# A change to a kernel

A Trainium2 kernel in raw Bass. Each change is traced through the code before it is run; then its result is given, and at the end why.

## The inputs

From the reference program:

~~~python
D_MODEL = 1024
BATCH = 1
SEQ = 512
DEPTH = 1
HEAD_DIM = 64
N_HEADS_TOTAL = D_MODEL // HEAD_DIM
A_HEADS = N_HEADS_TOTAL // 4
B_HEADS = 3 * N_HEADS_TOTAL // 8
C_HEADS = N_HEADS_TOTAL - A_HEADS - B_HEADS
C_KV_HEADS = 2
C_GROUP = C_HEADS // C_KV_HEADS
A_QK_DIM = HEAD_DIM // 2
A_V_DIM = HEAD_DIM
MOBA_BLOCK = 256
MOBA_TOPK = 3
MOBA_QCHUNK = 32
WINDOW = 128
DENSE_QBLOCK = 128
ALIBI_MAX = 8.0
A_Q_W = A_HEADS * 2 * A_QK_DIM
A_K_W = A_HEADS * 2 * A_QK_DIM
A_V_W = A_HEADS * A_V_DIM
B_W = B_HEADS * HEAD_DIM
C_Q_W = C_HEADS * HEAD_DIM
C_KV_W = C_KV_HEADS * HEAD_DIM
IN_WIDTH = A_Q_W + A_K_W + A_V_W + 3 * B_W + C_Q_W + 2 * C_KV_W
MIX_WIDTH = A_V_W + B_W + C_Q_W
PEER_HEADS = 8
PEER_NKEYS = 128
PEER_N = PEER_NKEYS * PEER_NKEYS
PEER_TOPK = 16
PEER_QDIM = 256
PEER_CHUNK = 128
N_MOD = 6
EPS = 1e-6
kernel_name = "hymba_diff_moba_swa_peer_adaln"
_drawn_inputs = setup_inputs
def setup_inputs(seed: int = 0) -> dict:
    key = jax.random.key(seed)
    ks = jax.random.split(key, 20)
    f32 = jnp.float32
    D = D_MODEL
    def nrm(k, shape, scale):
        return jax.random.normal(k, shape, f32) * scale
    return {
        "x": nrm(ks[0], (BATCH, SEQ, D), 1.0),
        "c": nrm(ks[1], (BATCH, D), 1.0),
        "norm1_g": 1.0 + nrm(ks[2], (DEPTH, D), 0.02),
        "norm2_g": 1.0 + nrm(ks[3], (DEPTH, D), 0.02),
        "w_ada": nrm(ks[4], (DEPTH, D, N_MOD * D), 0.5 * D ** -0.5),
        "b_ada": nrm(ks[5], (DEPTH, N_MOD * D), 0.02),
        "w_in": nrm(ks[6], (DEPTH, D, IN_WIDTH), D ** -0.5),
        "w_out": nrm(ks[7], (DEPTH, MIX_WIDTH, D), MIX_WIDTH ** -0.5),
        "lam_q1": nrm(ks[8], (DEPTH, A_QK_DIM), 0.1),
        "lam_k1": nrm(ks[9], (DEPTH, A_QK_DIM), 0.1),
        "lam_q2": nrm(ks[10], (DEPTH, A_QK_DIM), 0.1),
        "lam_k2": nrm(ks[11], (DEPTH, A_QK_DIM), 0.1),
        "subln_g": 1.0 + nrm(ks[12], (DEPTH, A_V_DIM), 0.02),
        "sinks": nrm(ks[13], (DEPTH, C_HEADS), 0.5),
        "peer_wq": nrm(ks[14], (DEPTH, D, PEER_HEADS * PEER_QDIM), D ** -0.5),
        "peer_keys": nrm(ks[15], (DEPTH, PEER_HEADS, 2, PEER_NKEYS, PEER_QDIM // 2), (PEER_QDIM // 2) ** -0.5),
        "peer_u": nrm(ks[16], (DEPTH, PEER_N, D), D ** -0.5),
        "peer_v": nrm(ks[17], (DEPTH, PEER_N, D), (PEER_HEADS * PEER_TOPK) ** -0.5),
        "final_g": 1.0 + nrm(ks[18], (D,), 0.02),
    }
def setup_inputs(seed=0):
    import zlib
    import numpy as np
    out = dict(_drawn_inputs(seed))
    spreads = {}
    factors = {'norm1_g': 8.0,
     'norm2_g': 8.0,
     'b_ada': 3.997,
     'lam_q1': 64.0,
     'lam_k1': 64.0,
     'lam_q2': 6.187,
     'lam_k2': 8.0,
     'subln_g': 8.0,
     'sinks': 64.0,
     'peer_wq': 3.691,
     'peer_keys': 3.719,
     'peer_u': 4.102,
     'peer_v': 3.717,
     'final_g': 8.142}
    for name, (base, spread) in spreads.items():
        noise = np.random.default_rng([zlib.crc32(name.encode()), seed]).standard_normal(out[name].shape)
        drawn = base * np.exp(spread * noise) if base else spread * noise
        out[name] = __import__('jax').numpy.asarray(drawn.astype(out[name].dtype))
    for name, factor in factors.items():
        out[name] = (out[name] * factor).astype(out[name].dtype)
    return out
~~~

## The kernel

This version passes the check below. Parts that the changes do not touch are left out, as marked.

~~~python
import numpy as np
import concourse.bass as bass
from concourse import mybir
from contextlib import ExitStack
P = 128
D, S = 1024, 512
KD = D // P
NT = S // P
HD = 64
NA, NB, NCH = 4, 6, 6
CG = NCH // 2
NHEADS = NA + NB + NCH
QK_TILES, V_COLS = 14, 768
IN_TILES = QK_TILES + V_COLS // P
PH, TOPK, NKEYS = 8, 16, 128
NCHUNK = NKEYS
GT = 1
# ... lines 18 to 20 left out
AHEAD = 8
SPILL = 40
EARLY = SPILL + AHEAD
MAIN = NCHUNK - SPILL
EPS = 1e-6
# ... lines 26 to 41 left out
def peer_block_kernel(nc, x, c_col, norm1_col, w_ada, b_ada, w_in, w_out, lam_vecs, subln_row, sinks_row,
                      norm2_row, wq, keys_t, peer_u, peer_v, u_t, final_row, out):
# ... lines 44 to 46 left out
    with ctx:
        def sb(name, shape, dt=f32):
            return ctx.enter_context(nc.sbuf_tensor(name, shape, dt))
        def sem(name):
            return ctx.enter_context(nc.semaphore(name))
# ... lines 52 to 55 left out
        x_sb = at("x_sb", 0, [P, NT, D])
        h2 = at("h2", 16, [P, NT, D])
        hT = at("hT", 32, [P, KD, S])
        ring_w = at("ring_w", 48, [P, 8, D])
        ring_a = at("ring_a", 80, [P, 8, D])
        qkT = at("qkT", 112, [P, QK_TILES, S])
        keys = at("keys", 140, [P, 2 * PH, NKEYS])
        a2_row = at("a2_row", 148, [P, D])
        sh2_row = at("sh2_row", 152, [P, D])
        v_sb = at("v_sb", 156, [P, NT, V_COLS])
        g1_row = at("g1_row", 168, [P, D])
        g2_row = at("g2_row", 172, [P, D])
        mod_acc = at("mod_acc", 176, [P, 2, 512])
        o_sb = at("o_sb", 180, [P, D])
        pT = at("pT", 104, [P, 2, S])
        oT = [at("oT0", 108, [P, 4, P]), at("oT1", 110, [P, 4, P])]
        a_act = at("a_act", 20, [P, AHEAD, DT])
        y0 = at("y0", 32, [P, D])
        g_in = at("g_in", 36, [P, 2, DT // GB, 4, GB])
        cols = at("cols", 36, [P, 3, DT])
        v_raw = at("v_raw", 48, [P, 2, D])
        h_hi = at("h_hi", 56, [P, KD, DT], f32r)
        h_lo = at("h_lo", 68, [P, KD, DT], f32r)
        u_raw = at("u_raw", 80, [P, 2, D])
        u_hi = at("u_hi", 88, [P, 2, D], f32r)
        u_lo = at("u_lo", 96, [P, 2, D], f32r)
        v_hi = at("v_hi", 112, [P, 2, D], f32r)
        v_lo = at("v_lo", 120, [P, 2, D], f32r)
# ... lines 84 to 89 left out
        rows = [at(f"row{j}", k, [P, D]) for j, k in enumerate((104, 108, 140, 144, 148, 152, 156, 160,
                                                                     136, 164, 168, 176))]
        fin_row = at("fin_row", 80, [P, D])
# ... lines 93 to 109 left out
        ss = sb("ss", [P, 3 * NT])
        rstd = sb("rstd", [P, 3 * NT])
# ... lines 112 to 119 left out
        si = sb("si", [P, NT, PH, 2, TOPK], u32)
        topp = sb("topp", [P, NT, PH, TOPK], u32)
        rep = mod_acc[:, 0, :]
        cand = mod_acc[:, 1, :].rearrange("p (h a b) -> p h a b", a=TOPK, b=TOPK)
        side_u = sb("side_u", [P, 2, PH * TOPK], u32)
        eidx = sb("eidx", [P, PH * TOPK], u32)
        gate = sb("gate", [P, NT, PH * TOPK])
        gsum = sb("gsum", [P, PH])
        iota16 = sb("iota16", [P, TOPK])
# ... lines 129 to 133 left out
        late = v_sb[:, :, :].rearrange("p t c -> p (t c)")
        sv = late[:, 0:1024].rearrange("p (t h s k) -> p t h s k", t=NT, h=PH, s=2)
        topv = late[:, 1024:1536].rearrange("p (t h k) -> p t h k", t=NT, h=PH)
        sif = late[:, 1536:1792].rearrange("p (h s k) -> p h s k", h=PH, s=2)
        side_f = late[:, 1792:2048].rearrange("p (s k) -> p s k", s=2)
        key_f = late[:, 2048:3072].rearrange("p (t s k) -> p t s k", t=NT, s=2)
# ... lines 140 to 144 left out
        sc = qkT[:, 0:8, :]
        qT = qkT[:, 8:11, :]
        bank = {n: ctx.enter_context(nc.psum_tensor("bank_" + n, [P, 512], f32))
                for n in ("S0", "S1", "S2", "T0", "T1", "O0", "O1", "G")}
        full = {n: sem("full_" + n) for n in bank}
        free = {n: sem("free_" + n) for n in bank}
        turn = {}
        fillings = dict.fromkeys(bank, 0)
        s_x, s_out = sem("x_loaded"), sem("out_stored")
        s_c, s_n1, s_lam, s_small = sem("c_loaded"), sem("norm1_loaded"), sem("lam_loaded"), sem("rows_loaded")
        s_ada = [sem("ada_loaded0"), sem("ada_loaded1")]
        s_win = [sem(f"w_loaded{j}") for j in range(8)]
        s_wout, s_keys, s_fin = sem("w_out_loaded"), sem("keys_loaded"), sem("final_loaded")
# ... lines 158 to 174 stand in the diff
        s_dot, s_dgelu, s_wgt, s_acc = sem("row_dots"), sem("row_gelus"), sem("row_weights"), sem("row_sums")
        s_hhi, s_hlo = sem("h_hi_ready"), sem("h_lo_ready")
        s_u, s_v = [sem("u_loaded0"), sem("u_loaded1")], [sem("v_loaded0"), sem("v_loaded1")]
        s_uhi, s_ulo, s_vhi, s_vlo = sem("u_hi_ready"), sem("u_lo_ready"), sem("v_hi_ready"), sem("v_lo_ready")
        s_a, s_gelu, s_pw, s_whi, s_w = sem("a_done"), sem("gelu_done"), sem("w_product"), sem("w_hi"), sem("w_ready")
        s_yv = sem("v_product_done")
        s_g = [sem("gates_loaded0"), sem("gates_loaded1")]
# ... lines 182 to 188 stand in the diff
        def after(eng, s, n):
            if isinstance(n, int) and n < 1:
                return
            eng.wait_ge(s, n)
        def within(i, last=NCHUNK - 1):
            return not isinstance(i, int) or i <= last
        def chunk_loop(eng, body, turns=((0, 1), (1, 9), (9, 10), (10, 11), (11, 12), (12, 15), (15, 16))):
            for first, end in turns:
                late = first * AHEAD >= MAIN
                if end - first == 1:
                    for c in range(AHEAD):
                        body(first * AHEAD + c, c, late, rows_of(first, c))
                else:
                    with eng.Fori(first, end) as t:
                        for c in range(AHEAD):
                            body(t * AHEAD + c, c, late, [] if late else rows_of(t, c))
        def place_of(n, g):
            return n % RING if isinstance(n, int) else g % RING
        def rows_of(t, c):
            first = (NCHUNK - EARLY) // AHEAD
            if not isinstance(t, int) or t < first:
                return [(12 * t + g, g) for g in range(12 * c // AHEAD, 12 * (c + 1) // AHEAD)]
            if t < first + 2:
                return [(12 * first + 4 * (t - first) + g, g) for g in range(4 * c // AHEAD, 4 * (c + 1) // AHEAD)]
            return []
        def chunk_of(m, late):
            if isinstance(m, int):
                late = m >= MAIN
            return m - MAIN if late else m + SPILL
        def over(i, c, n):
            return i // n if isinstance(i, int) else (i - c) // n + c // n
# ... lines 220 to 238 left out
        def done(eng, ins, s):
            tally[s.name] = tally.get(s.name, 0) + 1
            ins.then_inc(s, 1)
            eng.wait_ge(s, tally[s.name])
# ... lines 243 to 254 left out
        def _(pe):
# ... lines 256 to 266 left out
            for n in range(4):
                pe.wait_ge(s_accd, n + 1)
                for m in range(4):
                    at = n * 4 + m
                    pe.matmul(mcols[:, at:at + 1], mod_acc[:, n % 2, m * P:m * P + P], ones[:, 0:1],
# ... lines 272 to 283 left out
            def mod_row(n):
                ps = take("G", ("row", n))
                pe.wait_ge(s_accd, n + 1)
                pe.matmul(ps[:, :], ones[:, :], mod_acc[:, n % 2, :], start=True, stop=False)
# ... lines 288 to 337 left out
            def pv(J):
# ... lines 339 to 350 left out
                mm.then_inc(full[b] if j % 8 == 7 else s_pv, 1)
            def out_proj(i):
                for half in range(2):
                    b = f"T{half}"
                    ps = take(b, ("oT", i, half))
                    pe.wait_ge(s_o, i + 1)
# ... lines 357 to 381 left out
            pe.wait_ge(s_h2, NT)
# ... lines 383 to 389 left out
            def key_scores(e):
# ... lines 391 to 397 left out
                if e % 4 != 3:
                    mm.then_inc(s_qTu, 1)
# ... lines 400 to 414 left out
            def a_chunk(i, c, part=range(KD)):
# ... lines 416 to 418 left out
                if part[0] == 0:
                    after(pe, s_gelu, i - 1)
                    pe.wait_ge(s_uhi, i + 1)
                    pe.wait_ge(s_ulo, i + 1)
# ... lines 423 to 455 left out
            emptied(("cols", NT - GT - 1))
            pe.wait_ge(s_gt, DT // 4)
            def v_chunk(i, c):
# ... lines 459 to 461 left out
                first, last = isinstance(i, int) and i == 0, isinstance(i, int) and i == NCHUNK - 1
                for t in range(NT - GT):
                    tt = slice(t * P, t * P + P)
                    for n, (w, v) in enumerate(((w_hi, v_hi), (w_hi, v_lo), (w_lo, v_hi))):
                        for half in range(2):
                            mm = pe.matmul(y_bank[t][half][:, :], w[:, q, tt], v[:, q, half * 512:half * 512 + 512],
                                           start=(first and n == 0), stop=(last and n == 2))
                mm.then_inc(s_yv, 1)
            def both(m, c, late, _):
                v_chunk(m, c)
                if not late and not (isinstance(m, int) and m + EARLY >= NCHUNK):
                    a_chunk(m + EARLY, c)
            chunk_loop(pe, both, ((0, 1), (1, 10), (10, 11), (11, 15), (15, 16)))
# ... lines 475 to 488 left out
        def pv_done(eng, J):
# ... lines 490 to 492 left out
            else:
                eng.wait_ge(s_pv, J + 1 - (J + 1) // 8)
# ... lines 495 to 499 left out
        def _(sp):
            def ada(n):
                s, b = ADA_HALVES[n]
                if n >= 2:
                    sp.wait_ge(s_accd, n - 1)
                    half_used(sp, n - 2)
                dst = ring_a[:, 4 * (n % 2):4 * (n % 2) + 4, :].rearrange("p a b -> p (a b)")
                at = s * D + b * 512
                sp.dma_start(dst.rearrange("p (k c) -> p k c", k=KD),
                             w_ada[:, at:at + 512].rearrange("(k p) c -> p k c", p=P)).then_inc(s_ada[n % 2], 16)
                sp.dma_start(b_half[0:1, n % 2, :], b_ada[0:1, at:at + 512]).then_inc(s_ada[n % 2], 16)
            def win(e):
                if e >= 8:
                    b, n = turn[("qk", e - 8)]
                    sp.wait_ge(full[b], n)
                sp.dma_start(ring_w[:, e % 8, :], w_in[e]).then_inc(s_win[e % 8], 16)
            sp.dma_start(x_sb[:, :, :], x[0].rearrange("(t p) d -> p t d", p=P)).then_inc(s_x, 16)
# ... lines 517 to 526 left out
            for i in (2, 3):
                b, n = turn[("v", 2, i)]
                sp.wait_ge(full[b], n)
            sp.dma_start(w_outs[:, :, :], w_out.rearrange("(k p) d -> p k d", p=P)).then_inc(s_wout, 16)
            sp.dma_start(keys[:, :, :], keys_t).then_inc(s_keys, 16)
            sp.wait_ge(s_accd, 12)
            for e in range(2 * PH):
                if e >= 6:
                    b, n = turn[("q", e - 6)]
                    sp.wait_ge(full[b], n)
                sp.dma_start(ring_a[:, e % 6, :], wq[e]).then_inc(s_wq[e % 6], 16)
            def load_u(i, c):
                if within(i):
                    after(sp, s_ulo, i - 1)
                    sp.dma_start(u_raw[:, c % 2, :], u_t[bass.ds(i, 1)].rearrange("o p d -> p (o d)"))\
                      .then_inc(s_u[c % 2], 16)
            def load_v(m, c, late):
                if within(m):
                    after(sp, s_vlo, m - 1)
                    sp.dma_start(v_raw[:, c % 2, :], peer_v[bass.ds(chunk_of(m, late) * P, P), :])\
                      .then_inc(s_v[c % 2], 16)
            def load_g(q, parity, late):
                if within(q, NCHUNK // 4 - 1):
                    after(sp, s_pw, 4 * (q - 1))
                    sp.dma_start(g_in[:, parity, :, :, :].rearrange("p b i t -> p b (i t)"),
                                 gates[:, :, bass.ds(chunk_of(4 * q, late), 4), :].rearrange("b p i t -> p b (i t)"))\
                      .then_inc(s_g[parity], 16)
                    if late or (isinstance(q, int) and 4 * q >= MAIN):
                        sp.dma_start(a_act[:, 4 * parity:4 * parity + 4, :],
                                     spill[bass.ds(q * 4 - MAIN, 4)].rearrange("i p t -> p i t"))\
                          .then_inc(s_al[parity], 16)
            for e in (13, 14, 15):
                b, n = turn[("q", e)]
                sp.wait_ge(full[b], n)
            load_u(0, 0)
            load_u(1, 1)
            with sp.Fori(1, EARLY // 2 + 1) as two:
                load_u(2 * two, 0)
                load_u(2 * two + 1, 1)
            for parity in range(2):
                sp.wait_ge(s_gst[parity], 16 * (DT // GB // 2))
            sp.wait_ge(s_idx, NT)
            for q in range(2):
# ... lines 570 to 583 stand in the diff
            sp.wait_ge(s_out, 16 * NT)
        @block.gpsimd
        def _(pool):
            pool.memset(ident[:, :], 0.0).then_inc(s_const, 1)
            pool.memset(ones[:, :], 1.0).then_inc(s_const, 1)
            pool.iota(ndist[:, :], [[1, S]], base=-(S - P), channel_multiplier=-1,
                      allow_small_or_imprecise_dtypes=True).then_inc(s_const, 1)
            pool.iota(iota16[:, :], [[1, TOPK]], base=0, channel_multiplier=0,
                      allow_small_or_imprecise_dtypes=True).then_inc(s_const, 1)
            pool.iota(iota_k[:, :], [[1, NKEYS]], base=0, channel_multiplier=0,
                      allow_small_or_imprecise_dtypes=True).then_inc(s_const, 1)
            pool.wait_ge(s_const, 5)
            pool.affine_select(out=ident[:, :], in_=ident[:, :], compare_op=ALU.not_equal, fill=1.0, base=0,
                               pattern=[[-1, P]], channel_multiplier=1).then_inc(s_const, 1)
# ... lines 598 to 602 left out
            for k in range(KD):
                emptied(pool, ("h2T", k))
                pool.wait_ge(s_hhi, k + 1)
                pool.tensor_tensor(h_lo[:, k, :], hT[:, k, GT * P:S], h_hi[:, k, :].bitcast(f32), ALU.subtract)\
                    .then_inc(s_hlo, 1)
            def split_u(i, c):
# ... lines 609 to 611 left out
                pool.tensor_tensor(u_lo[:, c % 2, :], u_raw[:, c % 2, :], u_hi[:, c % 2, :].bitcast(f32),
                                   ALU.subtract).then_inc(s_ulo, 1)
            split_u(0, 0)
            for tile in range(NT - GT):
                chunks_before(pool, BEFORE[tile], lambda i, c: split_u(i + 1, c + 1))
                gate_blocks(pool, tile, lambda tb, parity, i, slot: split_u(i + 1, parity + 1))
            def gather(n, c):
# ... lines 619 to 621 left out
                if not isinstance(n, int) or n >= RING:
                    pool.wait_ge(s_dot, n + 1 - RING)
                    pool.sem_inc(s_clear, 1)
                    pool.wait_ge(s_acc, n + 1 - RING)
# ... lines 626 to 629 left out
                for table, slot in ((peer_u, 2 * place), (peer_v, 2 * place + 1)):
                    pool.indirect_dma_start(rows[slot][:, :], None, table[:, :],
# ... lines 632 to 638 left out
            def split_and_gather(m, c, late, numbers):
                for n, g in numbers:
                    gather(n + RING - 2, g + RING - 2)
                if not late:
                    split_u(m + EARLY + 1, c + 1)
            chunk_loop(pool, split_and_gather)
        @block.scalar
        def _(act):
            act.dma_start(c_in[:, :], c_col).then_inc(s_c, 16)
            act.dma_start(n1_col[:, :], norm1_col).then_inc(s_n1, 16)
            act.dma_start(lam_in[:, :, :].rearrange("p a b -> p (a b)"), lam_vecs.partition_broadcast(P))\
               .then_inc(s_lam, 16)
            act.dma_start(subln[:, :], subln_row.partition_broadcast(P)).then_inc(s_small, 16)
            act.dma_start(sinks[:, :], sinks_row.partition_broadcast(P)).then_inc(s_small, 16)
            act.dma_start(a2_row[:, :], norm2_row.partition_broadcast(P)).then_inc(s_small, 16)
            act.wait_ge(s_c, 16)
            act.activation(c_tmp[:, :], c_in[:, :], ACT.Exp, scale=-1.0).then_inc(s_ce, 1)
# ... lines 656 to 658 left out
            for i in range(NT):
                act.activation(xn[:, i, :], x_sb[:, i, :], ACT.Square, accum_out=ss[:, i:i + 1]).then_inc(s_ss, 1)
            act.wait_ge(s_ms, 1)
            act.activation(rstd[:, 0:NT], ss[:, 0:NT], ACT.Sqrt).then_inc(s_std, 1)
            emptied(act, "mod_cols")
            for k in range(KD):
                ps = taken(act, ("xT", k))
                act.activation(hT[:, k, :], ps[:, :], ACT.Identity, scale=a1_col[:, k:k + 1],
# ... lines 667 to 670 left out
            def exps(J):
                i, j = JOBS[J]
                kind, maps, scale, _, _, c, _ = plan[j]
                n = len(key_tiles(i, j)) * P
                for m in range(first_map[J], first_map[J] + len(maps)):
                    act.wait_ge(s_nm, m + 1)
                    act.activation(Sb[:, m % 8, 0:n], Sb[:, m % 8, 0:n], ACT.Exp, scale=scale,
                                   bias=nmax[:, m:m + 1], accum_out=den[:, m:m + 1]).then_inc(s_exp, 1)
# ... lines 679 to 682 left out
            def take_pT(J):
                n = len(key_tiles(*JOBS[J])) * P
                ps = taken(act, ("pT", J))
                if J >= 2:
                    pv_done(act, J - 2)
                act.activation(pT[:, J % 2, 0:n], ps[:, 0:n], ACT.Copy).then_inc(freeing(("pT", J)), 1)
            act.wait_ge(s_accd, 12)
            for J in range(N + 7):
# ... lines 691 to 694 left out
                if J >= 3 and (J - 3) % NHEADS == NHEADS - 1:
                    i = (J - 3) // NHEADS
                    act.wait_ge(s_sso, i + 1)
                    act.activation(sso[:, i, :, 1], sso[:, i, :, 0], ACT.Sqrt).then_inc(s_so, 1)
                if J >= 7 and (J - 7) % NHEADS == NHEADS - 1:
                    i = (J - 7) // NHEADS
                    act.wait_ge(s_ms, 2 + i)
                    act.activation(rstd[:, NT + i:NT + i + 1], ss[:, NT + i:NT + i + 1], ACT.Sqrt).then_inc(s_std, 1)
                if J >= 6 and (J - 6) % NHEADS == NHEADS - 1:
                    i = (J - 6) // NHEADS
                    for half in range(2):
                        ps = taken(act, ("oT", i, half))
                        if i >= 1 and half == 0:
                            taken(act, ("y", i - 1, 1))
                        act.activation(oT[half][:, :, :], ps[:, :].rearrange("p (a b) -> p a b", b=P),
                                       ACT.Copy).then_inc(freeing(("oT", i, half)), 1)
            for k in range(KD):
# ... lines 712 to 715 left out
                act.activation(h_hi[:, k, :], hT[:, k, GT * P:S], ACT.Copy).then_inc(s_hhi, 1)
            def take_scores(g):
                for i in range(NT):
                    ps = taken(act, ("sc", g, i))
                    n = g * NT + i
                    if n >= 8:
                        act.wait_ge(s_scu, n - 7)
                    act.activation(sc[:, n % 8, :], ps[:, :], ACT.Copy).then_inc(freeing(("sc", g, i)), 1)
            for e in range(2 * PH):
                ps = taken(act, ("q", e))
                if e >= 3:
                    last = e - 3
                    if last % 4 == 3:
                        taken(act, ("sc", last // 4, NT - 1))
                    else:
                        act.wait_ge(s_qTu, last + 1 - (last + 1) // 4)
# ... lines 732 to 741 left out
            def v_high(i, c):
# ... lines 743 to 745 left out
                act.wait_ge(s_v[c % 2], 16 * (over(i, c, 2) + 1))
# ... lines 747 to 759 left out
            def early(i, c):
                u_high(i + 1, c + 1)
                if isinstance(i, int) and i >= SPILL:
# ... lines 763 to 766 left out
            def exp_gates(n):
                tile = (n + GT) % NT
# ... lines 769 to 772 left out
            for tile in range(NT - GT):
# ... lines 774 to 791 left out
                    else:
                        gelu(i, slot, parity)
                gate_blocks(act, tile, take_gates)
            for parity in range(2):
                act.wait_ge(s_gst[parity], 16 * (DT // GB // 2))
            v_high(0, 0)
            def parts(m, c, late, numbers):
                v_high(m + 1, c + 1)
                for n, g in numbers:
                    act.wait_ge(s_dot, n + 1)
                    after(act, s_wgt, n - 1)
                    act.activation(act_g[:, g % 2:g % 2 + 1], dots[:, g % 2:g % 2 + 1], ACT.Gelu).then_inc(s_dgelu, 1)
                if not late:
                    u_high(m + EARLY + 1, c + 1)
# ... lines 806 to 814 stand in the diff
                return ap.to_broadcast(shape)
            dve.wait_ge(s_ce, 1)
            done(dve, dve.tensor_scalar(c_tmp[:, :], c_tmp[:, :], 1.0, None, ALU.add), s_dv)
            done(dve, dve.reciprocal(c_tmp[:, :], c_tmp[:, :]), s_dv)
            done(dve, dve.tensor_tensor(c_silu[:, :], c_in[:, :], c_tmp[:, :], ALU.mult), s_dv)
            dve.wait_ge(s_lam, 16)
            done(dve, dve.tensor_tensor(lam_prod[:, :, :], lam_in[:, 0:4:2, :], lam_in[:, 1:4:2, :], ALU.mult), s_dv)
            dve.tensor_reduce(lam_s[:, 0:2], lam_prod[:, :, :], AX, ALU.add).then_inc(s_lp, 1)
            dve.wait_ge(s_le, 1)
            done(dve, dve.tensor_tensor(lam_s[:, 4:5], lam_s[:, 3:4], lam_s[:, 2:3], ALU.subtract), s_dv)
            done(dve, dve.tensor_scalar(lam_s[:, 5:6], lam_s[:, 4:5], -LAM_INIT, None, ALU.add), s_dv)
            dve.wait_ge(s_small, 48)
            done(dve, dve.tensor_scalar(subln[:, :], subln[:, :], 1.0 - LAM_INIT, None, ALU.mult), s_dv)
            done(dve, dve.tensor_scalar(nsinks[:, :], sinks[:, :], -1.0, None, ALU.mult), s_dv)
            dve.wait_ge(s_ss, NT)
            dve.tensor_scalar(ss[:, 0:NT], ss[:, 0:NT], 1.0 / D, EPS, ALU.mult, ALU.add).then_inc(s_ms, 1)
            dve.wait_ge(s_std, 1)
            done(dve, dve.reciprocal(rstd[:, 0:NT], rstd[:, 0:NT]), s_dv)
            for i in range(NT):
                dve.tensor_scalar(xn[:, i, :], x_sb[:, i, :], rstd[:, i:i + 1], None, ALU.mult).then_inc(s_xn, 1)
            def mod_half(n):
                acc = mod_acc[:, n % 2, :]
# ... lines 837 to 841 left out
                done(dve, dve.tensor_scalar(acc, w[:, 0, :], c_silu[:, 0:1], None, ALU.mult), s_dv)
                for k in range(1, KD):
                    ins = dve.scalar_tensor_tensor(out=acc, in0=w[:, k, :], scalar=c_silu[:, k:k + 1], in1=acc,
                                                   op0=ALU.mult, op1=ALU.add)
                    if k < KD - 1:
                        done(dve, ins, s_dv)
                    else:
                        ins.then_inc(s_accd, 1)
            def mod_row(n):
                ps = taken(dve, ("row", n))
                dst = {2: g1_row, 4: a2_row, 3: sh2_row, 5: g2_row}[ADA_HALVES[n][0]]
                at = slice(512 * ADA_HALVES[n][1], 512 * ADA_HALVES[n][1] + 512)
                if ADA_HALVES[n][0] == 4:
                    ins = dve.scalar_tensor_tensor(out=dst[:, at], in0=ps[:, :], scalar=1.0, in1=dst[:, at],
                                                   op0=ALU.add, op1=ALU.mult)
                else:
                    ins = dve.tensor_copy(dst[:, at], ps[:, :])
                ins.then_inc(freeing(("row", n)), 1)
# ... lines 860 to 863 left out
            done(dve, dve.scalar_tensor_tensor(out=a1_col[:, :], in0=mcols[:, 0:8], scalar=1.0, in1=n1_col[:, :],
                                               op0=ALU.add, op1=ALU.mult), s_dv)
# ... lines 866 to 877 left out
            def soft_in(J):
                i, j = JOBS[J]
                kind, maps, scale, slope, _, c, _ = plan[j]
                n = len(key_tiles(i, j)) * P
                nd = ndist_w[:, 2 * P - n:2 * P] if kind == "C" else ndist[:, S - n:S]
                for m in range(first_map[J], first_map[J] + len(maps)):
                    ps = taken(dve, ("s", m))
                    map_bufs_free(dve, m)
                    dve.scalar_tensor_tensor(out=Sb[:, m % 8, 0:n], in0=nd, scalar=slope / scale, in1=ps[:, 0:n],
                                             op0=ALU.mult, op1=ALU.add).then_inc(freeing(("s", m)), 1)
                    emptied(dve, ("s", m))
                    done(dve, dve.tensor_reduce(mx[:, m:m + 1], Sb[:, m % 8, 0:n], AX, ALU.max), s_dv)
                    if kind == "C":
                        dve.tensor_scalar(nmax[:, m:m + 1], mx[:, m:m + 1], -scale, nsinks[:, c:c + 1],
                                          ALU.mult, ALU.min).then_inc(s_nm, 1)
                    else:
                        dve.tensor_scalar(nmax[:, m:m + 1], mx[:, m:m + 1], -scale, None, ALU.mult).then_inc(s_nm, 1)
            def post(J):
# ... lines 896 to 899 left out
                if kind == "A":
                    a = i * NA + c
                    r = ra[:, a, 0:1]
                    dve.reciprocal(rden[:, i, j:j + 1], den[:, m:m + 1]).then_inc(s_rden, 1)
                    done(dve, dve.reciprocal(r, den[:, m + 1:m + 2]), s_dv)
                    done(dve, dve.scalar_tensor_tensor(out=r, in0=den[:, m:m + 1], scalar=lam_s[:, 5:6], in1=r,
                                                       op0=ALU.mult, op1=ALU.mult), s_dv)
                    n = len(key_tiles(i, j)) * P
                    one, two = Sb[:, m % 8, 0:n], Sb[:, (m + 1) % 8, 0:n]
                    dve.scalar_tensor_tensor(out=one, in0=two, scalar=r, in1=one,
                                             op0=ALU.mult, op1=ALU.add).then_inc(s_comb, 1)
                    return
                if kind == "C":
                    a = i * NCH + c
                    dve.wait_ge(s_es, a + 1)
                    done(dve, dve.tensor_tensor(den[:, m:m + 1], den[:, m:m + 1], esink[:, a:a + 1], ALU.add), s_dv)
                dve.reciprocal(rden[:, i, j:j + 1], den[:, m:m + 1]).then_inc(s_rden, 1)
            def heads_out(i):
# ... lines 918 to 922 left out
                for b in range(2):
                    dve.tensor_tensor(o_sb[:, b * 512:b * 512 + 512].rearrange("p (h d) -> p h d", d=HD),
                                      bank[f"O{b}"][:, :].rearrange("p (h d) -> p h d", d=HD),
                                      rden[:, i, 8 * b:8 * b + 8].unsqueeze(2).to_broadcast([P, 8, HD]),
                                      ALU.mult).then_inc(free[f"O{b}"], 1)
# ... lines 928 to 931 left out
                done(dve, dve.tensor_tensor(sq, oa, oa, ALU.mult), s_dv)
                done(dve, dve.tensor_reduce(sso[:, i, :, 0], sq, AX, ALU.add), s_dv)
                dve.tensor_scalar(sso[:, i, :, 0], sso[:, i, :, 0], 1.0 / HD, EPS, ALU.mult, ALU.add).then_inc(s_sso, 1)
                dve.wait_ge(s_so, i + 1)
# ... lines 936 to 938 left out
                dve.tensor_tensor(oa, oa, subln[:, :].unsqueeze(1).to_broadcast([P, NA, HD]), ALU.mult).then_inc(s_o, 1)
            flat = mod_acc[:, :, :].rearrange("p a b -> p (a b)")
            def second_norm(i):
# ... lines 942 to 944 left out
                dve.tensor_scalar(ss[:, r], ss[:, r], 1.0 / D, EPS, ALU.mult, ALU.add).then_inc(s_ms, 1)
# ... lines 946 to 949 left out
                dve.tensor_tensor(h2[:, i, :], h2[:, i, :], sh2_row[:, :], ALU.add).then_inc(s_h2, 1)
            def add_mixer(i):
                for half in range(2):
                    at = slice(512 * half, 512 * half + 512)
                    ps = taken(dve, ("y", i, half))
                    dve.tensor_tensor(mod_acc[:, half, :], ps[:, :], g1_row[:, at], ALU.mult)\
                       .then_inc(freeing(("y", i, half)), 1)
                    emptied(dve, ("y", i, half))
                    ins = dve.tensor_tensor(x_sb[:, i, at], x_sb[:, i, at], mod_acc[:, half, :], ALU.add)
# ... lines 959 to 969 left out
            dve.wait_ge(s_h2, NT)
            def best16(src, values, places, copy):
                step = s_dv
                for a, v in zip(src, values):
                    last = dve.max(v[:, 0:8], a)
                    if a is not src[-1]:
                        last.then_inc(step, 1)
                        tally[step.name] += 1
                done(dve, last, step)
                for a, v, q, t in zip(src, values, places, copy):
                    dve.max_index(q[:, 0:8], v[:, 0:8], a)
                    last = dve.match_replace(t, v[:, 0:8], a, -3.0e38)
                    if a is not src[-1]:
                        last.then_inc(step, 1)
                        tally[step.name] += 1
                done(dve, last, step)
                for t, v in zip(copy, values):
                    last = dve.max(v[:, 8:16], t)
                    if t is not copy[-1]:
                        last.then_inc(step, 1)
                        tally[step.name] += 1
                done(dve, last, step)
                for t, v, q in zip(copy, values, places):
                    last = dve.max_index(q[:, 8:16], v[:, 8:16], t)
                    if t is not copy[-1]:
                        last.then_inc(step, 1)
                        tally[step.name] += 1
                done(dve, last, step)
            for g in range(4):
                for i in range(NT):
# ... lines 1000 to 1005 left out
                    for a in range(2):
                        h = 2 * g + a
                        ins = dve.tensor_tensor(cand[:, a, :, :],
                                                sv[:, i, h, 0, :].unsqueeze(2).to_broadcast([P, TOPK, TOPK]),
                                                sv[:, i, h, 1, :].unsqueeze(1).to_broadcast([P, TOPK, TOPK]), ALU.add)
                        if a:
                            ins.then_inc(s_scu, 1)
                    dve.wait_ge(s_scu, n + 1)
# ... lines 1014 to 1016 left out
            HK = PH * TOPK
            def decode(i):
                gt = gate[:, i, :].rearrange("p (h k) -> p h k", k=TOPK)
                done(dve, dve.tensor_tensor(gt, topv[:, i, :, :], topv[:, i, :, 0:1].to_broadcast([P, PH, TOPK]),
# ... lines 1021 to 1026 left out
                for s in range(2):
                    hot = onehot.rearrange("p (a b) -> p a b", b=TOPK)
                    done(dve, dve.tensor_tensor(hot, iota16[:, :].unsqueeze(1).to_broadcast([P, HK, TOPK]),
                                                side_f[:, s, :].unsqueeze(2).to_broadcast([P, HK, TOPK]),
                                                ALU.is_equal), s_dv)
                    for h in range(PH):
                        hot = onehot.rearrange("p (h k a) -> p h k a", k=TOPK, a=TOPK)[:, h, :, :]
                        ins = dve.tensor_tensor(hot, hot, sif[:, h, s, :].unsqueeze(1).to_broadcast([P, TOPK, TOPK]),
                                                ALU.mult)
                        tally[s_dv.name] += 1
                        ins.then_inc(s_dv, 1)
                    dve.wait_ge(s_dv, tally[s_dv.name])
                    done(dve, dve.tensor_reduce(key_f[:, i, s, :], onehot.rearrange("p (a b) -> p a b", b=TOPK),
                                                AX, ALU.add), s_dv)
                if i < GT:
                    done(dve, dve.scalar_tensor_tensor(out=eidx[:, :], in0=key_f[:, i, 0, :], scalar=float(NKEYS),
                                                       in1=key_f[:, i, 1, :], op0=ALU.mult, op1=ALU.add), s_dv)
                dve.wait_ge(s_ge, tally[s_gd.name])
                done(dve, dve.tensor_reduce(gsum[:, :], gt, AX, ALU.add), s_dv)
                done(dve, dve.reciprocal(gsum[:, :], gsum[:, :]), s_dv)
                done(dve, dve.tensor_tensor(gt, gt, gsum[:, :].unsqueeze(2).to_broadcast([P, PH, TOPK]),
                                            ALU.mult), s_idx)
# ... lines 1049 to 1051 left out
            for tile in range(NT - GT):
                decode(tile + GT)
                if tile == NT - GT - 1:
# ... lines 1055 to 1059 left out
                def hot_first(tb, parity, i, slot):
                    for b in range(GB // 4):
                        B = tb * (GB // 4) + b
                        after(dve, s_gm, B - 1)
                        for tok in range(4):
                            n = tb * GB + 4 * b + tok
                            dve.tensor_scalar(hot_i[:, b % 2, tok, :], iota_k[:, :], cols[:, 0, bass.ds(n, 1)],
                                              cols[:, 2, bass.ds(n, 1)], ALU.is_equal, ALU.mult)
# ... lines 1068 to 1071 left out
            done(dve, dve.memset(y0[:, :], 0.0), s_dv)
# ... lines 1073 to 1075 left out
            def weigh(i, c, late):
                dve.wait_ge(s_g[(c // 4) % 2], 16 * (over(i, c, 8) + 1))
                if late:
                    dve.wait_ge(s_al[c // 4], 2 * (i - c) - 2 * MAIN + 16)
                else:
                    dve.wait_ge(s_gelu, i + SPILL + 1)
                dve.tensor_tensor(w_f[:, :].rearrange("p (b t) -> p b t", t=GB),
                                  a_act[:, c, :].rearrange("p (b t) -> p b t", t=GB),
                                  g_in[:, (c // 4) % 2, :, c % 4, :], ALU.mult).then_inc(s_pw, 1)
# ... lines 1085 to 1091 left out
            def row_sum(n, c):
                q = slice(c % 2, c % 2 + 1)
                dve.wait_ge(s_dgelu, n + 1)
                dve.tensor_tensor(wgt[:, q], act_g[:, q], gate[:, 0, bass.ds(n, 1)], ALU.mult).then_inc(s_wgt, 1)
                dve.wait_ge(s_wgt, n + 1)
                after(dve, s_acc, n)
                place = place_of(n, c)
                dve.wait_ge(s_got[2 * place + 1], 16 * (over(n, c, RING) + 1))
                dve.scalar_tensor_tensor(out=y0[:, :], in0=rows[2 * place + 1][:, :], scalar=wgt[:, q], in1=y0[:, :],
                                         op0=ALU.mult, op1=ALU.add).then_inc(s_acc, 1)
            def chunk(i, c, late, numbers):
                weigh(i, c, late)
                dve.wait_ge(s_vhi, i + 1)
                dve.tensor_tensor(v_lo[:, c % 2, :], v_raw[:, c % 2, :], v_hi[:, c % 2, :].bitcast(f32), ALU.subtract)\
                   .then_inc(s_vlo, 1)
                for n, g in numbers:
                    after(dve, s_dot, n)
                    place = place_of(n, g)
                    dve.wait_ge(s_got[2 * place], 16 * (over(n, g, RING) + 1))
                    dve.scalar_tensor_tensor(out=junk[:, :], in0=rows[2 * place][:, :], scalar=1.0, in1=h2[:, 0, :],
                                             op0=ALU.mult, op1=ALU.mult, accum_out=dots[:, g % 2:g % 2 + 1])\
                       .then_inc(s_dot, 1)
                    if not isinstance(n, int) or n:
# ... lines 1115 to 1143 stand in the diff
    a = {n: np.asarray(v) for n, v in inputs.items()}
    qa, ka, va, qb, kb, vb, qc, kc, vc = np.split(
        np.arange(a["w_in"].shape[2]), np.cumsum([256, 256, 256, 384, 384, 384, 384, 128]))
    qc = qc.reshape(2, CG, HD).transpose(1, 0, 2).reshape(-1)
    order = np.concatenate([qa, ka, qb, kb, qc, kc, va, vb, vc])
    w_in = a["w_in"][0][:, order].reshape(KD, P, IN_TILES, P).transpose(2, 1, 0, 3).reshape(IN_TILES, P, D)
    w_out = a["w_out"][0].reshape(NHEADS, HD, D)[[head[-1] for head in head_plan()]].reshape(D, D)
    wq = a["peer_wq"][0].reshape(KD, P, 2 * PH, P).transpose(2, 1, 0, 3).reshape(2 * PH, P, D)
    data = {
        "x": a["x"], "c_col": a["c"].reshape(KD, P).T, "norm1_col": a["norm1_g"].reshape(KD, P).T,
        "w_ada": a["w_ada"][0], "b_ada": a["b_ada"], "w_in": w_in, "w_out": w_out,
        "lam_vecs": np.concatenate([a[n][0] for n in ("lam_q1", "lam_k1", "lam_q2", "lam_k2")]),
        "subln_row": a["subln_g"][0], "sinks_row": a["sinks"][0], "norm2_row": a["norm2_g"][0], "wq": wq,
        "keys_t": a["peer_keys"][0].transpose(3, 0, 1, 2).reshape(P, 2 * PH, NKEYS),
        "peer_u": a["peer_u"][0], "peer_v": a["peer_v"][0],
        "u_t": a["peer_u"][0].reshape(NCHUNK, P, KD, P).transpose(0, 3, 2, 1).reshape(NCHUNK, P, D),
        "final_row": a["final_g"],
# ... lines 1161 to 1167 left out
    args.append(nc.dram_tensor("out_0", (1, S, D), mybir.dt.float32, kind="ExternalOutput").ap())
    peer_block_kernel(nc, *args)
    return run(nc, [arrays], core_ids=[0]).results[0]["out_0"]
~~~

## The check

Each version is built for the chip and then run in the instruction-level simulator with its race detector on. The run must end, and the outputs must be finite and agree with the reference within bounds. A version can fail by a data race, a semaphore race, a deadlock, NaN or inf, wrong values, a read of memory that it has not written, or a refusal by the build. The simulator fills memory that was never written with NaN and refuses most reads of bytes that still belong to an earlier tile. The race detector takes semaphore waits and drains, with what follows from them, as order. Queue order serves between TensorE's matmuls and transposes, except in the row-tile case below; on another engine it does not order a compute instruction's write after an earlier compute instruction's read, whatever the distance. It also counts as data races, when nothing orders them, two engines on one PSUM bank and 32-partition quadrant, reads included; two matmuls from different row tiles of one tiling mode into one bank and quadrant; and two Pool instructions in which different Q7 cores both read or both write the same 16 partitions, the cores being counted from each operand's start partition. A wait on an engine's compute instruction covers its earlier compute instructions. Most reads of SBUF or PSUM bytes last written under another tensor's name are refused, padding included.

## Change 1, to the kernel above

~~~diff
--- before.py
+++ after.py
@@ -158,17 +158,15 @@
         s_wq = [sem(f"wq_loaded{j}") for j in range(6)]
         s_const = sem("constants_made")
         s_accd, s_modu, s_rows = sem("mod_summed"), sem("mod_used"), sem("mod_rows_ready")
-        s_winu, s_wqu = sem("w_in_used"), sem("wq_used")
-        s_dv, s_ac = sem("vector_steps"), sem("scalar_steps")
+        s_dv = sem("vector_steps")
         s_ce, s_ss, s_ms, s_std, s_xn = sem("exp_c"), sem("squares"), sem("mean_squares"), sem("std"), sem("xn_ready")
-        s_a1, s_hT, s_qk, s_v = sem("mod_cols_ready"), sem("hT_ready"), sem("qk_ready"), sem("v_ready")
         s_rden = sem("denominators_inverted")
         s_lp, s_le = sem("lam_sums"), sem("lam_exps")
         s_nm, s_exp, s_es, s_comb = sem("nmax_ready"), sem("exp_done"), sem("sink_exp"), sem("probs_ready")
-        s_pt, s_pTr, s_pv = sem("probs_transposed"), sem("pT_ready"), sem("pv_done")
-        s_sso, s_so, s_o, s_oTr, s_y = sem("o_squares"), sem("o_std"), sem("o_ready"), sem("oT_ready"), sem("oproj_done")
-        s_x1, s_h2, s_h2T = sem("x1_ready"), sem("h2_ready"), sem("h2T_ready")
-        s_qT, s_qTu, s_sc, s_scu = sem("qT_ready"), sem("qT_used"), sem("scores_ready"), sem("scores_used")
+        s_pv = sem("pv_done")
+        s_sso, s_so, s_o = sem("o_squares"), sem("o_std"), sem("o_ready")
+        s_x1, s_h2 = sem("x1_ready"), sem("h2_ready")
+        s_qTu, s_scu = sem("qT_used"), sem("scores_used")
         s_gd, s_ge, s_idx = sem("gate_shifted"), sem("gate_exp"), sem("experts_ready")
         s_got = [sem(f"row_got{j}") for j in range(2 * RING)]
         s_stg, s_clear = sem("staged"), sem("slots_cleared")
@@ -182,7 +180,7 @@
         s_hot, s_gm, s_gt = sem("hot_rows_ready"), sem("gates_made"), sem("gates_taken")
         s_as, s_al = [sem("gelus_stored0"), sem("gelus_stored1")], [sem("gelus_loaded0"), sem("gelus_loaded1")]
         s_gst = [sem("gates_stored0"), sem("gates_stored1")]
-        s_x2, s_f2, s_fs, s_res = sem("x2_ready"), sem("x2_squares"), sem("x2_std"), sem("result_ready")
+        s_x2, s_f2, s_fm, s_fs, s_res = (sem(n) for n in ("x2_ready", "x2_squares", "x2_mean", "x2_std", "result_ready"))
         gates = nc.dram_tensor("gates", [DT // GB, P, NCHUNK, GB], f32).ap()
         spill = nc.dram_tensor("spill", [SPILL, P, DT], f32).ap()
         y_bank = [[bank["S0"], bank["S1"]], [bank["S2"], bank["T0"]], [bank["T1"], bank["G"]]]
@@ -570,14 +568,15 @@
                 load_g(q, q, False)
                 load_v(q, q, False)
             def loads(m, c, late, _):
+                if isinstance(m, int) and m == MAIN:
+                    sp.wait_ge(s_ulo, NCHUNK)
+                    sp.dma_start(fin_row[:, :], final_row.partition_broadcast(P)).then_inc(s_fin, 16)
                 load_v(m + 2, c, late)
                 if not late:
                     load_u(m + EARLY + 2, c)
                 if c % 4 == 3:
                     load_g(over(m, c, 4) + 2, c // 4, late)
             chunk_loop(sp, loads)
-            sp.wait_ge(s_ulo, NCHUNK)
-            sp.dma_start(fin_row[:, :], final_row.partition_broadcast(P)).then_inc(s_fin, 16)
             for i in range(NT):
                 sp.wait_ge(s_res, i + 1)
                 sp.dma_start(out[0, i * P:i * P + P, :], x_sb[:, i, :]).then_inc(s_out, 16)
@@ -806,9 +805,25 @@
                     if within(m + EARLY):
                         act.wait_ge(s_pw, m + 1)
                     gelu(m + EARLY, c, c)
-            chunk_loop(act, parts)
-            act.wait_ge(s_f2, 1)
-            act.activation(rstd[:, 2 * NT:3 * NT], ss[:, 2 * NT:3 * NT], ACT.Sqrt).then_inc(s_fs, 1)
+            def squares(i):
+                act.activation(rows[0][:, :], x_sb[:, i, :], ACT.Square,
+                               accum_out=ss[:, 2 * NT + i:2 * NT + i + 1]).then_inc(s_f2, 1)
+            def std(n, lo, hi):
+                act.wait_ge(s_fm, n + 1)
+                act.activation(rstd[:, 2 * NT + lo:2 * NT + hi], ss[:, 2 * NT + lo:2 * NT + hi], ACT.Sqrt)\
+                   .then_inc(s_fs, 1)
+            def parts_and_tile(m, c, late, numbers):
+                parts(m, c, late, numbers)
+                if isinstance(m, int) and m == NCHUNK - AHEAD + 1:
+                    act.wait_ge(s_x2, 1)
+                    squares(0)
+                    std(0, 0, GT)
+            chunk_loop(act, parts_and_tile)
+            for i in range(GT, NT):
+                act.wait_ge(s_x2, 1 + 2 * (i - GT + 1))
+                act.wait_ge(s_f2, i)
+                squares(i)
+            std(1, GT, NT)
         @block.vector
         def _(dve):
             def bcast(ap, shape):
@@ -1115,29 +1130,36 @@
                         row_sum(n - 1, g - 1 if g else 11)
                     if isinstance(n, int) and n == PH * TOPK - 1:
                         row_sum(n, g)
-            chunk_loop(dve, chunk)
-            dve.wait_ge(s_acc, PH * TOPK)
+            last_y = rows[1][:, 0:512], rows[1][:, 512:1024]
+            def last_norm(n, lo, hi):
+                r = slice(2 * NT + lo, 2 * NT + hi)
+                dve.wait_ge(s_f2, (NT - GT) * n + 1)
+                done(dve, dve.tensor_scalar(ss[:, r], ss[:, r], 1.0 / D, EPS, ALU.mult, ALU.add), s_fm)
+                dve.wait_ge(s_fs, n + 1)
+                done(dve, dve.reciprocal(rstd[:, r], rstd[:, r]), s_dv)
+                dve.wait_ge(s_fin, 16)
+                for i in range(lo, hi):
+                    dve.scalar_tensor_tensor(out=x_sb[:, i, :], in0=x_sb[:, i, :],
+                                             scalar=rstd[:, 2 * NT + i:2 * NT + i + 1],
+                                             in1=fin_row[:, :], op0=ALU.mult, op1=ALU.mult).then_inc(s_res, 1)
+            def chunk_and_tile(m, c, late, numbers):
+                if isinstance(m, int) and m == NCHUNK - AHEAD:
+                    dve.wait_ge(s_acc, PH * TOPK)
+                    done(dve, dve.tensor_tensor(y0[:, :], y0[:, :], g2_row[:, :], ALU.mult), s_dv)
+                    dve.tensor_tensor(x_sb[:, 0, :], x_sb[:, 0, :], y0[:, :], ALU.add).then_inc(s_x2, 1)
+                chunk(m, c, late, numbers)
+                if isinstance(m, int) and m == NCHUNK - AHEAD + 1:
+                    last_norm(0, 0, GT)
+            chunk_loop(dve, chunk_and_tile)
             dve.wait_ge(s_yv, NCHUNK)
-            dve.wait_ge(s_fin, 16)
-            done(dve, dve.tensor_tensor(y0[:, :], y0[:, :], g2_row[:, :], ALU.mult), s_dv)
-            done(dve, dve.tensor_tensor(x_sb[:, 0, :], x_sb[:, 0, :], y0[:, :], ALU.add), s_dv)
             for i in range(GT, NT):
                 for half in range(2):
                     part = slice(512 * half, 512 * half + 512)
-                    done(dve, dve.tensor_tensor(mod_acc[:, half, :], y_bank[i - GT][half][:, :], g2_row[:, part],
+                    done(dve, dve.tensor_tensor(last_y[half], y_bank[i - GT][half][:, :], g2_row[:, part],
                                                 ALU.mult), s_dv)
-                    done(dve, dve.tensor_tensor(x_sb[:, i, part], x_sb[:, i, part], mod_acc[:, half, :], ALU.add), s_dv)
-            for i in range(NT):
-                done(dve, dve.tensor_tensor_reduce(out=flat, in0=x_sb[:, i, :], in1=x_sb[:, i, :], scale=1.0,
-                                                   scalar=0.0, op0=ALU.mult, op1=ALU.add,
-                                                   accum_out=ss[:, 2 * NT + i:2 * NT + i + 1]), s_dv)
-            last = slice(2 * NT, 3 * NT)
-            dve.tensor_scalar(ss[:, last], ss[:, last], 1.0 / D, EPS, ALU.mult, ALU.add).then_inc(s_f2, 1)
-            dve.wait_ge(s_fs, 1)
-            done(dve, dve.reciprocal(rstd[:, last], rstd[:, last]), s_dv)
-            for i in range(NT):
-                dve.scalar_tensor_tensor(out=x_sb[:, i, :], in0=x_sb[:, i, :], scalar=rstd[:, 2 * NT + i:2 * NT + i + 1],
-                                         in1=fin_row[:, :], op0=ALU.mult, op1=ALU.mult).then_inc(s_res, 1)
+                    ins = dve.tensor_tensor(x_sb[:, i, part], x_sb[:, i, part], last_y[half], ALU.add)
+                    ins.then_inc(s_x2, 1)
+            last_norm(1, GT, NT)
 def kernel(**inputs):
     import concourse.bacc as bacc
     from concourse.bass_utils import run_bass_kernel_spmd as run
~~~

### Trace

1. The hunks in order.
 - Semaphores: about a dozen names go, among them `s_winu`, `s_ac`, `s_a1`, `s_hT`, the first `s_v`, `s_pt`, `s_y`, `s_qT` and `s_sc`. `s_fm` ("x2_mean") is new.
 - SP: the `fin_row` load moves from after the loop to m == MAIN.
 - ACT: `squares` (Square into `rows[0]`, accumulating into `ss[:, 8+i]`) and `std` are new. Tile 0 runs at m = 121, tiles 1 to 3 after the loop.
 - DVE: tile 0's residual moves to m = 120 and its norm to m = 121. `last_y` in `rows[1]` replaces `mod_acc`. `tensor_tensor_reduce` goes.

2. Removed semaphores. Does printed code still use any? `s_v` is rebound by `s_u, s_v = [...]`, so `s_v[c % 2]` is the list. `s_qTu`, `s_scu`, `s_pv`, `s_so`, `s_o`, `s_x1` and `s_h2` stay. `done(...)` on DVE uses `s_dv`, which stays. No printed line uses a removed name. Uses in left-out lines cannot be judged here.

3. Is m an integer where the new tests need it? The default turns are (0,1),(1,9),(9,10),(10,11),(11,12),(12,15),(15,16). MAIN = 128 - 40 = 88 = 11*8 falls in turn (11,12), which is unrolled. 120 and 121 fall in (15,16), also unrolled. Each branch is emitted exactly once.

4. The `fin_row` move. `fin_row` covers KiB 80 to 84, which is slot 0 of `u_raw` (80 to 88). Can a later `load_u` overwrite it? `load_u(m + 50)` runs for m ≤ 87 and `within` stops it at 127, so the last is issued at m = 77; at m = 88 `late` is true. Are the old reads finished? SP waits `s_ulo` 128, meaning Pool's last `split_u`. That subtraction reads both `u_raw` and ACT's `u_hi`, so ACT's conversion precedes it by data; the wait lines themselves are left out, but this is the same wait the old placement used. `u_hi` at 88, `u_lo` at 96 and `v_raw` at 48 lie outside those bytes.

5. Could SP hang at that wait? `split_u(m + 49)` reaches 127 at Pool's m = 78. `u_high(127)` is also ACT's m = 78, and PE's `a_chunk(125)` is m = 77. By m = 88 SP has issued `load_v` through 87 + 2 = 89 and `load_g` through q = 21 + 2 = 23 (chunks 92 to 95). The engines can therefore reach m = 78 and beyond with SP standing still. Pool's gathers wait on `s_dot` and `s_acc` of rows six back, which DVE reaches without SP. There is no cycle.

6. DVE at m = 120: `dve.wait_ge(s_acc, PH * TOPK)`. `rows_of` gives 12 rows a turn for t < 10 (120 rows), then 4 each for t = 10 and 11, total 128. `row_sum(127)` is issued in turn 11, so the 128 increments lie earlier in DVE's queue. `y0 *= g2_row` is waited by `done`, then x_sb[0] is added with `s_x2` = 1. `y0` (32 to 36) misses `g_in` at 36, and `g2_row` (172 to 176) lies between `rows[10]` at 168 and `rows[11]` at 176. Intact.

7. ACT at m = 121 writes `rows[0]` (104 to 108). Earlier accesses are the gathers of peer_u at place 0 and DVE's dot reads. DVE waited `s_got` for each gather, and ACT's `s_x2` ≥ 1 follows a DVE instruction issued after the `s_acc` 128 wait. That covers every dot. Could a gather still be in flight? 128 rows exist and `row_sum` consumes each place; the bound inside `gather` is left out. Neighbours `u_lo` (96 to 104) and `v_hi` (112 to 120) are not touched.

8. The handshake at m = 121. ACT: `parts(121)`, `s_x2` ≥ 1, Square → `s_f2` 1, wait `s_fm` 1. DVE: `chunk(121)`, wait `s_f2` 1, scale → `s_fm` 1, wait `s_fs` 1. Could `chunk(121)` need ACT beyond its blocked point? It needs `s_vhi` ≥ 122, made by `v_high(121)` in ACT's m = 120. Could `parts(121)` need DVE beyond chunk 121? `v_high(122)` needs load 122, which needs `s_vlo` ≥ 121, from chunk 120, and the slot used by chunk 120, whose weights DVE has already issued. `numbers` is empty. `s_fin` ≥ 16 was launched at SP's m = 88. No cycle is visible; the left-out lines of `weigh` sit on DVE, while ACT's printed `parts` makes no weights.

9. Tile 0's norm data. Square writes ss[8]; DVE scales it after `s_f2`; ACT's Sqrt reads after `s_fm`, writes rstd[8]; DVE inverts after `s_fs` and waits through `done`. x_sb[0] is overwritten only after `s_f2` ≥ 1, so ACT's read is over, and that same chain orders DVE's own add before its later use. The slices `ss[:, 8:9]` and `ss[:, 9:12]` are disjoint, as are those of `rstd`, and each element is written before it is read.

10. The final loop reuses `last_y`. The x_sb add has no wait of its own, so does mul(2, half 0) overwrite `rows[1][:, 0:512]` before add(1, half 0) has read it? Sequence: mul(1,0) waited; add(1,0); mul(1,1) waited on `s_dv`, which covers add(1,0); add(1,1); mul(2,0). For half 1, mul(2,0)'s wait covers add(1,1) before mul(2,1). Every reuse has one waited instruction in between. The first write of `rows[1]` follows the `s_acc` 128 wait, so the `row_sum` reads are finished, and the bytes are read back under the same name.

11. Counts after the loop. `s_x2`: 1, then 3, 5 and 7 after tiles 1, 2 and 3; ACT waits 1 + 2*(i - 0) = 3, 5, 7 for i = 1, 2, 3. `s_f2` waits i = 1, 2, 3 order each rewrite of `rows[0]` after the previous Square. `last_norm(1, 1, 4)` waits `s_f2` ≥ 3*1 + 1 = 4, the fourth Square. `s_fm` goes to 2 through the tally, ACT's `std(1)` waits 2, and `s_fs` 2 returns. `s_res` reaches 4 on DVE, matching SP's waits. Each of these semaphores has a single incrementing engine, so no wait can be met by a different engine's increment.

12. PSUM and operands. `y_bank` is read only after `s_yv` 128, one PSUM input per multiply, with 512 fp32 columns; no ACT instruction touches PSUM there. Square with an accumulator into SBUF repeats the form of the first norm. The removed waits (`s_fin`, `s_acc`) reappear before the first use of their data. The arithmetic is unchanged: sum/D + EPS, square root, reciprocal, times x and `fin_row`.

13. Weighing. The riskiest new accesses are ACT's scratch in `rows[0]`, closed by `act.wait_ge(s_x2, 1)` behind `dve.wait_ge(s_acc, PH * TOPK)`, and the `last_y` reuse, closed by the `done` on the other half. No fault was found in the printed lines, so the version is expected to pass; a left-out use of a removed name remains the main doubt.

Verdict before the run: it passes the check (chance of passing: 88 in 100).

### Result

The version passed the check.

## Why change 1 passed

A near version deadlocked:

~~~text
DeadlockException: Deadlock detected!
simulate(): machine quiescent with 6 timeline(s) still parked — deadlock:
  Core 0: DVE waits for SP, SP waits for DVE.
  The program has branches, so an instruction said to be still to come may never run.
  Core 0: DVE is stuck at I-13166 (TensorScalarPtr, kernel.py:1143): final_loaded (Sem134) is 0 and must be >= 16. SP I-4908 (DMACopy, kernel.py:580) would add 16, but comes 4 instructions after I-4900, where SP is stuck.
[cut]
~~~

From that version to this one:

~~~diff
--- before.py
+++ after.py
@@ -159,15 +159,13 @@
         s_const = sem("constants_made")
         s_accd, s_modu, s_rows = sem("mod_summed"), sem("mod_used"), sem("mod_rows_ready")
-        s_winu, s_wqu = sem("w_in_used"), sem("wq_used")
-        s_dv, s_ac = sem("vector_steps"), sem("scalar_steps")
+        s_dv = sem("vector_steps")
         s_ce, s_ss, s_ms, s_std, s_xn = sem("exp_c"), sem("squares"), sem("mean_squares"), sem("std"), sem("xn_ready")
-        s_a1, s_hT, s_qk, s_v = sem("mod_cols_ready"), sem("hT_ready"), sem("qk_ready"), sem("v_ready")
         s_rden = sem("denominators_inverted")
         s_lp, s_le = sem("lam_sums"), sem("lam_exps")
         s_nm, s_exp, s_es, s_comb = sem("nmax_ready"), sem("exp_done"), sem("sink_exp"), sem("probs_ready")
-        s_pt, s_pTr, s_pv = sem("probs_transposed"), sem("pT_ready"), sem("pv_done")
-        s_sso, s_so, s_o, s_oTr, s_y = sem("o_squares"), sem("o_std"), sem("o_ready"), sem("oT_ready"), sem("oproj_done")
-        s_x1, s_h2, s_h2T = sem("x1_ready"), sem("h2_ready"), sem("h2T_ready")
-        s_qT, s_qTu, s_sc, s_scu = sem("qT_ready"), sem("qT_used"), sem("scores_ready"), sem("scores_used")
+        s_pv = sem("pv_done")
+        s_sso, s_so, s_o = sem("o_squares"), sem("o_std"), sem("o_ready")
+        s_x1, s_h2 = sem("x1_ready"), sem("h2_ready")
+        s_qTu, s_scu = sem("qT_used"), sem("scores_used")
         s_gd, s_ge, s_idx = sem("gate_shifted"), sem("gate_exp"), sem("experts_ready")
         s_got = [sem(f"row_got{j}") for j in range(2 * RING)]
@@ -571,4 +569,7 @@
                 load_v(q, q, False)
             def loads(m, c, late, _):
+                if isinstance(m, int) and m == MAIN:
+                    sp.wait_ge(s_ulo, NCHUNK)
+                    sp.dma_start(fin_row[:, :], final_row.partition_broadcast(P)).then_inc(s_fin, 16)
                 load_v(m + 2, c, late)
                 if not late:
@@ -577,6 +578,4 @@
                     load_g(over(m, c, 4) + 2, c // 4, late)
             chunk_loop(sp, loads)
-            sp.wait_ge(s_ulo, NCHUNK)
-            sp.dma_start(fin_row[:, :], final_row.partition_broadcast(P)).then_inc(s_fin, 16)
             for i in range(NT):
                 sp.wait_ge(s_res, i + 1)
~~~

The riskiest place is the early tile 0 norm: at `m == NCHUNK - AHEAD + 1` (121), with six chunks still to come, `last_norm(0, 0, GT)` executes `dve.wait_ge(s_fin, 16)`. It holds because SP issues the `fin_row` load inside `loads` under `m == MAIN` (88). Its own gate, `sp.wait_ge(s_ulo, NCHUNK)`, can be met there: `split_u(m + EARLY + 1, c + 1)` reaches 127 at m = 78, and SP's last `load_u(m + EARLY + 2, c)` was at m = 77.

The near version kept that load after `chunk_loop(sp, loads)`. DVE, parked after chunk 121, has raised `s_vlo` to 122. `load_v(i)` waits `after(sp, s_vlo, i - 1)`, so `load_v(124)` needs 123, from chunk 122, which sits behind DVE's parked instruction. The message agrees: `final_loaded (Sem134) is 0 and must be >= 16`, and the SP copy "comes 4 instructions after I-4900, where SP is stuck". Counting copies, the `fin_row` load is fourth after `load_v(124)` (125, 126, 127, then `fin_row`), so I-4900 is likely that copy. The deciding rule, from the code and the message: each engine runs its queue in order, so a wait inside a loop cannot depend on a load queued behind loads which that same loop must release in later trips.

On a chip. No chip run of this version is shown, and a pass in the simulator leaves that open.

The trace in hindsight. The forecast was right. Step 8 decided it, with "`s_fin` ≥ 16 was launched at SP's m = 88", resting on step 5's proof that SP's `s_ulo` wait can be met there. Step 13 names the `rows[0]` scratch as riskiest; the near version's run shows the `fin_row` load's place was the one that broke. Steps 2 and 4 (the conversion's waits), 7 (the bound inside `gather`) and 8 (the rest of `weigh`) rested partly on left-out lines. The pass settles in the simulator that no removed semaphore name was still needed, that no gather raced the `rows[0]` and `rows[1]` scratch, and that the tile 0 handshake completes.

To carry over. When a consumer's wait moves from after a loop into its late trips, check that the producing load is queued ahead of every load whose own wait needs later trips of that consumer, and that the load's gate can already be met at its new place.
